# A change to a kernel

A Trainium2 kernel in Tile. Each change is traced through the code before it is run; then its result is given, and at the end why.

## The inputs

From the reference program:

~~~python
D_MODEL = 1024
BATCH = 1
SEQ = 256
DEPTH = 2
SSM_WIDTH = D_MODEL // 4
SSM_GROUP = 16
SSM_GROUPS = SSM_WIDTH // SSM_GROUP
SSM_STATE = 64
HEAD_DIM = 64
DSA_HEADS = (3 * D_MODEL // 8) // HEAD_DIM
DSA_WIDTH = DSA_HEADS * HEAD_DIM
DSA_LATENT = 2 * HEAD_DIM
IDX_HEADS = 4
IDX_DIM = 64
TOPK_MAX = 256
FOX_HEADS = (3 * D_MODEL // 8) // HEAD_DIM
FOX_WIDTH = FOX_HEADS * HEAD_DIM
REL_BUCKETS = 32
REL_MAX_EXACT = 16
REL_MAX_DIST = 128
FFN_HIDDEN = 2816
BLOCK_Q = 128
EPS = 1e-6
NEG = -1e30
IN_SPLITS = (SSM_WIDTH, DSA_WIDTH, DSA_LATENT, IDX_HEADS * IDX_DIM, IDX_DIM, IDX_HEADS,
             FOX_WIDTH, FOX_WIDTH, FOX_WIDTH, FOX_HEADS, D_MODEL, D_MODEL, D_MODEL)
IN_WIDTH = sum(IN_SPLITS)
kernel_name = 'hybrid_s5_dsa_fox_gated_block'
~~~

The reference program's inputs, by name, type and shape:

~~~text
x: float32 [1, 256, 1024]
ffn1_norm: float32 [2, 1024]
ffn1_w_gate: float32 [2, 1024, 2816]
ffn1_w_up: float32 [2, 1024, 2816]
ffn1_w_down: float32 [2, 2816, 1024]
mix_norm: float32 [2, 1024]
w_in: float32 [2, 1024, 5322]
ssm_lambda_re: float32 [2, 16, 64]
ssm_lambda_im: float32 [2, 16, 64]
ssm_log_dt: float32 [2, 16]
ssm_b_re: float32 [2, 16, 64, 16]
ssm_b_im: float32 [2, 16, 64, 16]
ssm_c_re: float32 [2, 16, 16, 64]
ssm_c_im: float32 [2, 16, 16, 64]
ssm_d: float32 [2, 256]
ssm_w_glu: float32 [2, 256, 512]
dsa_kv_norm: float32 [2, 128]
dsa_w_uk: float32 [2, 128, 64]
dsa_w_uv: float32 [2, 128, 64]
rel_bias: float32 [32, 6]
fox_b_f: float32 [2, 6]
w_branch_ssm: float32 [2, 256, 1024]
w_branch_dsa: float32 [2, 384, 1024]
w_branch_fox: float32 [2, 384, 1024]
w_out: float32 [2, 1024, 1024]
ffn2_norm: float32 [2, 1024]
ffn2_w_gate: float32 [2, 1024, 2816]
ffn2_w_up: float32 [2, 1024, 2816]
ffn2_w_down: float32 [2, 2816, 1024]
final_norm: float32 [1024]
~~~

## The kernel

This version passes the check below. Parts that the changes do not touch are left out, as marked.

~~~python
import math
from contextlib import ExitStack
import numpy as np
import concourse.bass as bass
import concourse.tile as tile
from concourse import mybir
F32 = mybir.dt.float32
F32R = mybir.dt.float32r
I32 = mybir.dt.int32
AF = mybir.ActivationFunctionType
OP = mybir.AluOpType
AX = mybir.AxisListType
PSUM = bass.MemoryType.PSUM
DRAM = bass.MemoryType.DRAM
P = 128
T = 256
D = 1024
KT = D // P
F = 2816
FK = F // P
L = 2
H = 6
HD = 64
TOPK = 64
NEG = -1e30
EPS = 1e-6
MAGIC = 12582912.0
U0, QB0, X0, QC0, V0, G0 = 0, 256, 640, 1092, 1860, 2250
CKV, QI, KI, WI, XW = 0, 128, 384, 448, 452
FC, VW = 384, 390
C_FFN1, C_MIX, C_FFN2, C_KV, C_D, C_LRE, C_LIM, C_DT, C_N = 0, 16, 32, 48, 50, 54, 70, 86, 102
ORDER = [("gate", "dsa", 0), ("gate", "dsa", 1), ("gate", "fox", 0), ("gate", "fox", 1), ("gate", "ssm", 0),
         ("branch", "dsa", 0), ("branch", "fox", 0), ("gate", "ssm", 1),
         ("glu", "ssm", 0), ("branch", "ssm", 0), ("branch", "dsa", 1), ("branch", "fox", 1), ("branch", "ssm", 1)]
GATE = {"ssm": 0, "dsa": 1, "fox": 2}
BRANCH_K = {"ssm": 2, "dsa": 3, "fox": 3}
RAW_BUFS = 4
PIECE_BUFS = 4
AHEAD = 3
LATENCY = 0.2
TICK = 1.5
BACKLOG = 2.5
EAGER = 0.0
SLOPE = 0.0
ST_BUFS = 3
SPILL = 0.3, 2.5
def f_chunks():
    return [(c, min(512, F - c)) for c in range(0, F, 512)]
def plan(a):
    units = []
    def add(w, k0, nk, c0, n):
        k = k0
        while k < k0 + nk:
            m = min(2 if len(units) > 1 else 1, k0 + nk - k)
            units.append((w[k * P:(k + m) * P, c0:c0 + n].rearrange("(k p) c -> p k c", p=P), m, n))
            k += m
    def ffn(l, which):
        wg, wu, wd = (a[f"{which}_w_{n}"][l] for n in ("gate", "up", "down"))
        for i, (c0, n) in enumerate(f_chunks()):
            order = [(wg, 0), (wu, 0), (wg, 4), (wu, 4)] if i == 0 else [(wg, 0), (wg, 4), (wu, 0), (wu, 4)]
            for w, k0 in order:
                add(w, k0, 4, c0, n)
        for d in range(2):
            for k0 in range(0, FK, 4):
                add(wd, k0, min(4, FK - k0), d * 512, 512)
    def mix(l):
        w = a["w_in"][l]
        for k0 in (0, 4):
            add(w, k0, 4, X0, XW)
            add(w, k0, 4, U0, 256)
        for c0, n in ((V0, VW), (QB0, 384), (QC0, 512), (QC0 + 512, 256)):
            for k0 in (0, 4):
                add(w, k0, 4, c0, n)
        for kind, name, d in ORDER:
            if kind == "gate":
                for k0 in (0, 4):
                    add(w, k0, 4, G0 + GATE[name] * D + d * 512, 512)
            elif kind == "glu":
                add(a["ssm_w_glu"][l], 0, 2, 0, 512)
            else:
                add(a[f"w_branch_{name}"][l], 0, BRANCH_K[name], d * 512, 512)
        for k0 in (0, 4):
            for d in range(2):
                add(a["w_out"][l], k0, 4, d * 512, 512)
    for l in range(L):
        ffn(l, "ffn1")
        mix(l)
        ffn(l, "ffn2")
    return units
class Clock:
    def __init__(self):
        self.t = dict.fromkeys(("pe", "dve", "act", "pool", "dma"), 0.0)
        self.done = {}
    def ready(self, ap):
        return self.done.get(ap.tensor.name, 0.0)
    def put(self, eng, cost, outs, ins):
        start = max([self.t[eng]] + [self.ready(x) for x in ins])
        self.t[eng] = start + cost
        for x in outs:
            self.done[x.tensor.name] = start + cost + (2.0 if eng == "dma" else LATENCY)
    def late(self, eng, cost, out, src):
        self.t[eng] += 1.0
        self.done[out.tensor.name] = max(self.t[eng], self.ready(src)) + cost + 2.0
    @staticmethod
    def cost(eng, op, out, aps, kw):
        n = 1
        for d in out.shape[1:]:
            n *= d
        if eng == "pe":
            if op == "transpose":
                return 0.107
            return (4 if aps[1].dtype == F32 else 1) * max(n / 2380, out.shape[0] / 1200)
        scalars = sum(x.shape[1:] == (1,) or list(x.shape[1:]) == [1] for x in aps[2:])
        if eng == "act":
            return 0.05 + n / 1200 + 0.045 * scalars + (0.13 if "accum_out" in kw else 0)
        if eng == "pool":
            return 0.14 + n * (2.15e-3 if op == "tensor_tensor" else 3.4e-3 if scalars else 1.15e-3)
        if op == "tensor_tensor_reduce":
            scalars = 0
        if op in ("max", "match_replace"):
            n = max(x.shape[-1] for x in aps)
        fast = op in ("tensor_scalar", "tensor_copy", "memset") and not any("ps_" in x.tensor.name for x in aps)
        return 0.07 + n * (0.52e-3 if fast else 1.04e-3) + 0.06 * scalars
class Engine:
    def __init__(self, eng, name, clock):
        self.eng, self.name, self.clock = eng, name, clock
    def __getattr__(self, op):
        f = getattr(self.eng, op)
        def call(*args, **kw):
            aps = [x for x in list(args) + list(kw.values()) if isinstance(x, bass.AP)]
            if op == "dma_start":
                n = 4
                for d in args[0].shape:
                    n *= d
                if self.name == "sp":
                    self.clock.put("dma", n / 360e3, aps[:1], aps[1:])
                else:
                    self.clock.late(self.name, n / 360e3, aps[0], aps[1])
            elif aps:
                outs = aps[:1] + [x for k, x in kw.items() if k == "accum_out"]
                if op == "tensor_tensor_reduce":
                    outs.append(aps[-1])
                self.clock.put(self.name, Clock.cost(self.name, op, aps[0], aps, kw), outs, aps[1:])
            return f(*args, **kw)
        return call
class Engines:
    def __init__(self, nc, clock):
        self.tensor = Engine(nc.tensor, "pe", clock)
        self.vector = Engine(nc.vector, "dve", clock)
        self.scalar = Engine(nc.scalar, "act", clock)
        self.gpsimd = Engine(nc.gpsimd, "pool", clock)
        self.sync = Engine(nc.sync, "sp", clock)
BANK = "bank"
class Trunk:
    def __init__(self, ctx, tc, a, out):
        self.clock = Clock()
        self.tc, self.nc, self.a, self.out = tc, Engines(tc.nc, self.clock), a, out
        self.ctx = ctx
        nc = self.nc
        pool = lambda **kw: ctx.enter_context(tc.tile_pool(**kw))
        self.const = pool(name="const", bufs=1)
        self.hpool = pool(name="h", bufs=1)
        self.rawp = pool(name="raw", bufs=RAW_BUFS)
        self.piecep = pool(name="piece", bufs=PIECE_BUFS)
        self.small = pool(name="small", bufs=2)
        self.accp = pool(name="acc", bufs=4, space=PSUM)
        self.tp = pool(name="tps", bufs=3, space=PSUM)
        self.yp = pool(name="yps", bufs=1, space=PSUM)
        self.dram = pool(name="scratch", bufs=2, space=DRAM)
        self.tlive, self.tcount = {}, 0
        self.bg, self.wait, self.rank = [], {}, {}
        self.spill = False
        self.units = plan(a)
        self.raw, self.split_tiles = {}, {}
        self.n_dma = self.n_split = self.n_used = 0
    def bank_free(self):
        return self.tcount - 3 not in self.tlive
    def talloc(self):
        i = self.tcount
        assert self.bank_free(), "a scratch bank is still held"
        self.tcount += 1
        t = self.tp.tile([P, 512], F32, tag="t", name="ps_t")
        self.tlive[i] = t
        return i, t
    def bank(self):
        yield BANK
        return self.talloc()
    def tfree(self, i):
        del self.tlive[i]
    def spawn(self, gen, rank=0):
        self.rank[gen] = rank
        self.wait[gen] = None
        self.bg.append(gen)
        self.bg.sort(key=self.rank.get)
        return gen
    def step(self, g):
        self.now = g
        try:
            self.wait[g] = next(g)
        except StopIteration:
            self.bg.remove(g)
    def blocked(self, g):
        w = self.wait[g]
        if w is BANK:
            return not self.bank_free()
        return not w() if callable(w) else w in self.bg
    def when(self, g):
        w = self.wait[g]
        return self.clock.ready(w) if isinstance(w, bass.AP) else 0.0
    def tick(self):
        t = self.clock.t
        now = t["pe"]
        while t["pe"] < now + TICK:
            for g in self.bg:
                if not self.blocked(g) and self.when(g) <= t["pe"] + EAGER and max(t["dve"], t["act"]) <= now + BACKLOG - SLOPE * self.rank[g]:
                    self.step(g)
                    break
            else:
                return
    def finish(self, *gens):
        while any(g in self.bg for g in gens):
            left = [g for g in gens if g in self.bg and not self.blocked(g)]
            left += [g for g in self.bg if g not in gens and not self.blocked(g)]
            assert left, "no generator can go on"
            self.step(min(left, key=lambda g: (g not in gens, self.when(g))))
    def feed_dma(self, upto):
        while self.n_dma < min(upto, len(self.units)):
            ap, nk, n = self.units[self.n_dma]
            t = self.rawp.tile([P, 2, 512], F32, tag="raw", name="raw")
            self.nc.sync.dma_start(t[:, :nk, :n], ap)
            self.raw[self.n_dma] = t
            self.n_dma += 1
    def feed_split(self, upto):
        nc = self.nc
        while self.n_split < min(upto, len(self.units)):
# ... lines 236 to 239 left out
            hi = self.piecep.tile([P, 2, 512], F32R, tag="hi", name="hi")
            lo = self.piecep.tile([P, 2, 512], F32R, tag="lo", name="lo")
# ... lines 242 to 261 left out
    def acc(self, n=2):
        return [self.accp.tile([P, 512], F32, tag="acc", name="ps_acc") for _ in range(n)]
    def mm_tok(self, ps, xs, k0, nk, n, first, last):
        mm = self.nc.tensor.matmul
        for k, hi, lo in self.weights(nk, n):
            k += k0
            xh, xl = xs(k)
            for t in range(2):
                c = slice(t * P, t * P + P)
                mm(ps[t][:, :n], xh[:, c], hi, start=k == first, stop=False)
                mm(ps[t][:, :n], xh[:, c], lo, start=False, stop=False)
                mm(ps[t][:, :n], xl[:, c], hi, start=False, stop=k == last)
                if t == 0:
                    self.tick()
# ... lines 276 to 288 left out
    def hx(self, k):
        hi, lo = self.hT[k // 4]
        return hi[:, k % 4], lo[:, k % 4]
    def ts(self, o, i, s1, s2=None, op0=OP.mult, op1=None, eng=None):
        eng = eng or self.nc.vector
        if op1 is None:
            eng.tensor_scalar(o, i, s1, None, op0=op0)
        else:
            eng.tensor_scalar(o, i, s1, s2, op0=op0, op1=op1)
    def scale_rows(self, o, i, s):
        if self.clock.t["act"] < self.clock.t["dve"]:
            self.nc.scalar.activation(o, i, AF.Copy, scale=s)
        else:
            self.ts(o, i, s)
    def copy(self, o, i):
        if self.clock.t["act"] < self.clock.t["dve"]:
            self.nc.scalar.activation(o, i, AF.Copy)
        else:
            self.nc.vector.tensor_copy(o, i)
    def rsqrt(self, y, v, between=None):
        w = v.shape[1]
        m = self.small.tile([P, 2], F32, tag="rsqm", name="rsqm")[:, :w]
        t = self.small.tile([P, 2], F32, tag="rsqt", name="rsqt")[:, :w]
# ... lines 312 to 321 left out
    def poly(self, q, z, coefs):
        self.ts(q, z, coefs[0])
        for i, c in enumerate(coefs[1:]):
            self.nc.vector.scalar_tensor_tensor(q, q, float(c), z, op0=OP.add, op1=OP.mult)
            if i % 3 == 2:
                yield
# ... lines 328 to 366 left out
    def squares(self, src, ch, ss, ts=(0, 1)):
        for t in ts:
            j = self.small.tile([P, 512], F32, tag="junk", name="junk", bufs=1)
            self.nc.scalar.activation(j, src[:, t, ch * 512:ch * 512 + 512], AF.Square, accum_out=ss[:, t, ch:ch + 1])
        if ch == 0:
            self.ts(ss[:, :, 0], ss[:, :, 0], 1.0 / D, EPS, OP.mult, OP.add)
    def rstd_of(self, ss):
        v = self.small.tile([P, 2], F32, tag="var", name="var")
        r = self.small.tile([P, 2], F32, tag="rstd", name="rstd")
        self.nc.vector.scalar_tensor_tensor(v, ss[:, :, 1], 1.0 / D, ss[:, :, 0], op0=OP.mult, op1=OP.add)
        self.rsqrt(r, v)
        return r
# ... lines 379 to 403 left out
    def new_hT(self, ch):
        return tuple(self.hpool.tile([P, 4, T], F32R, tag=f"h{ch}{n}", name=f"h{ch}{n}") for n in "hl")
# ... lines 406 to 421 left out
    def last_chunk(self, ps, xs):
        nc, x, y = self.nc, self.x, self.y
        mm = nc.tensor.matmul
        tiles = list(self.weights(4, 512))
# ... lines 426 to 435 left out
        def add(t):
            nc.vector.scalar_tensor_tensor(x[:, t, h], ps[t], 0.5, x[:, t, h], op0=OP.mult, op1=OP.add)
            self.squares(x, 1, self.ss, (t,))
        add(0)
        for t in range(2):
            nc.vector.tensor_tensor(y[:, t, h], x[:, t, h], self.fn[:, h], op=OP.mult)
            v = self.small.tile([P, 2], F32, tag="var", name="var")[:, :1]
            r = self.small.tile([P, 2], F32, tag="rstd", name="rstd")[:, :1]
# ... lines 444 to 449 left out
    def new_ss(self):
        self.ss = self.small.tile([P, 2, 2], F32, tag="ss", name="ss")
        self.nexthT = [None, None]
    def ffn(self, nxt):
# ... lines 454 to 457 left out
        with tc.tile_pool(name="ffn", bufs=1) as pool:
            ath = pool.tile([P, FK, T], F32R, name="ath")
            atl = pool.tile([P, FK, T], F32R, name="atl")
# ... lines 461 to 476 left out
            for ci, (c0, n) in enumerate(f_chunks()):
# ... lines 478 to 495 left out
                s = pool.tile([P, 2, 512], F32, tag="s", name="s")
                act = pool.tile([P, 2, 512], F32, tag="act", name="act", bufs=2)
# ... lines 498 to 525 left out
    def mix(self, l, nxt):
# ... lines 527 to 531 left out
        with tc.tile_pool(name="mix", bufs=1) as pool:
            self.mp = pool
            self.wuk = pool.tile([P, P], F32, name="wuk")
            self.wuv = pool.tile([P, HD], F32, name="wuv")
            self.bf = pool.tile([P, H], F32, name="bf")
# ... lines 537 to 547 left out
            rhalf = pool.tile([P, 2], F32, name="rhalf")
            self.ts(rhalf, rstd, 0.5)
            diag = pool.tile([P, 2, P], F32, tag="kd", name="diag")
# ... lines 551 to 555 left out
            rb = pool.tile([P, T], F32, name="rb")
            rb8 = pool.tile([P, T], F32, name="rb8")
# ... lines 558 to 560 left out
            xs = pool.tile([P, 2, XW], F32, tag="bl1", name="xs")
# ... lines 562 to 564 left out
            uT = pool.tile([P, 2, T], F32, name="uT")
            self.scaled(uT, [pu[0]], rb, 2)
            gen_x = self.spawn(self.indexer(l, xs), 2)
            gen_s = self.spawn(self.ssm(l, uT), 4)
            vs = pool.tile([P, 2, VW], F32, name="vs")
            pv = self.acc()
# ... lines 571 to 575 left out
            qbT = pool.tile([P, 3, T], F32, name="qbT")
# ... lines 577 to 581 left out
            qcT = pool.tile([P, 3, T], F32, name="qcT")
            kcT = pool.tile([P, 3, T], F32, name="kcT")
# ... lines 584 to 592 left out
            self.scaled(kcT[:, 1:3], pk, rb, 2)
            gen_f = self.spawn(self.fox(gen_g, qcT, kcT, vs), 3)
            gate, merged, left = {}, [None, None], [3, 3]
            mgens = []
            self.new = [None, None]
            for kind, name, d in ORDER:
                if kind == "gate":
                    g = gate[name, d] = pool.tile([P, 2, 512], F32, tag="gate", name="gate", bufs=5)
# ... lines 601 to 605 left out
                    continue
                if kind == "glu":
                    self.finish(gen_s)
                    self.ssm_T = self.glu()
                    continue
                if name != "ssm":
                    self.finish(*((gen_x,) if name == "dsa" else (gen_g, gen_f)))
                hi, lo = getattr(self, f"{name}_T")
                nk = BRANCH_K[name]
                pb = self.acc()
                self.mm_tok(pb, lambda k: (hi[:, k], lo[:, k]), 0, nk, 512, 0, nk - 1)
                g = gate[name, d]
                left[d] -= 1
                for t in range(2):
# ... lines 620 to 638 left out
    def scaled(self, o, ps, r, n):
        for i in range(0, n, 2):
            m = min(2, n - i)
            self.nc.vector.tensor_tensor(o[:, i:i + m], ps[i // 2][:, :m * T].rearrange("p (k t) -> p k t", t=T),
                                         r.unsqueeze(1).to_broadcast([P, m, T]), op=OP.mult)
    PARTS = ((slice(0, P), 0, P), (slice(P, 384), 1, T))
    def indexer(self, l, xs):
        nc, pool = self.nc, self.mp
        stt = nc.vector.scalar_tensor_tensor
        kd = pool.tile([P, 2, 2, HD], F32, tag="kd", name="kd")
        nc.vector.tensor_copy(kd, xs[:, :, KI:KI + HD].unsqueeze(2).to_broadcast([P, 2, 2, HD]))
        wi = pool.tile([P, 2, 4], F32, name="wi")
# ... lines 651 to 657 left out
        qiT = pool.tile([P, 2, T], F32, name="qiT")
# ... lines 659 to 665 left out
        kiT = pool.tile([P, T], F32, name="kiT")
# ... lines 667 to 669 left out
        score = pool.tile([P, 384], F32, tag="pt1", name="score", bufs=2)
        for h in range(4):
# ... lines 672 to 676 left out
            rel = pool.tile([P, 384], F32, tag="st1", name="rel", bufs=ST_BUFS)
# ... lines 678 to 682 left out
        sc = pool.tile([P, 2], F32, name="sc")
        for t in range(2):
            j = self.small.tile([P, 512], F32, tag="junk", name="junk", bufs=1)
            nc.scalar.activation(j[:, :P], xs[:, t, CKV:CKV + P], AF.Square, accum_out=sc[:, t:t + 1])
        latent = self.spawn(self.latent(l, xs, sc), 1)
        for rd in range(TOPK // 8):
            for c, t, n in self.PARTS:
                m8 = pool.tile([P, 8], F32, tag="m8", name="m8", bufs=2)
# ... lines 691 to 693 left out
        madd = pool.tile([P, 384], F32, name="madd")
        self.ts(madd, score, -2e38, NEG, OP.is_gt, OP.mult)
        def bias(h):
            bm = pool.tile([P, 384], F32, tag="bm", name="bm", bufs=2)
            for c, t, n in self.PARTS:
                nc.gpsimd.tensor_tensor(bm[:, c], madd[:, c], self.biasT[:, h, T - n:], op=OP.add)
            return bm
        yield latent
        yield from self.attend(self.qbT, lambda h, r: self.kdT[r, :], bias, lambda h, t: self.vd[:, t], "1")
    def latent(self, l, xs, sc):
        nc, pool = self.nc, self.mp
        self.ts(sc, sc, 1.0 / P, EPS, OP.mult, OP.add)
        rc = pool.tile([P, 2], F32, name="rc")
        self.rsqrt(rc, sc)
        yield
        cn = pool.tile([P, 2, P], F32, name="cn")
# ... lines 710 to 716 left out
        cT = pool.tile([P, T], F32, name="cT")
# ... lines 718 to 725 left out
        self.kdT = pool.tile([P, T], F32, name="kdT")
        nc.scalar.activation(self.kdT, ps[:, :T], AF.Copy)
        self.vd = pool.tile([P, 2, HD], F32, name="vd")
        nc.scalar.activation(self.vd, ps[:, T:T + P].rearrange("p (t d) -> p t d", t=2), AF.Copy)
        self.tfree(i)
    def attend(self, qT, keys, bias, vals, s):
        nc, pool = self.nc, self.mp
        hi = pool.tile([P, 3, T], F32R, tag=f"bh{s}", name="bh")
        lo = pool.tile([P, 3, T], F32R, tag=f"bl{s}", name="bl")
        setattr(self, "dsa_T" if s == "1" else "fox_T", (hi, lo))
        scored, used = [], [0]
        def scores():
            bm = bias(0)
            for h in range(H):
# ... lines 740 to 747 left out
                x = pool.tile([P, 384], F32, tag=f"st{s}", name="st", bufs=ST_BUFS)
                mn, rs = (pool.tile([P, 2], F32, tag=f"{n}{s}", name=n, bufs=4) for n in ("mn", "rs"))
# ... lines 750 to 757 left out
        for h in range(H):
# ... lines 759 to 761 left out
            ri = pool.tile([P, 2], F32, tag=f"ri{s}", name="ri", bufs=2)
# ... lines 763 to 771 left out
            x = pool.tile([P, 384], F32, tag=f"pt{s}", name="pt", bufs=2)
# ... lines 773 to 790 left out
    def forget(self, l, vs):
        nc, pool = self.nc, self.mp
        tt, stt = nc.vector.tensor_tensor, nc.vector.scalar_tensor_tensor
        tmp = [pool.tile([P, 2, H], F32, name=f"ft{i}") for i in range(6)]
# ... lines 795 to 815 left out
        cum = pool.tile([H, T], F32, name="cum")
        ls = pool.tile([H, T], F32, name="ls")
# ... lines 818 to 820 left out
        scr = self.dram.tile([H, T], F32, name="cumd")
# ... lines 822 to 829 left out
        self.cumq = pool.tile([P, 2, H], F32, name="cumq")
# ... lines 831 to 833 left out
    def spread(self, scr, p):
        n = self.mp.tile([P, 2, T], F32, tag="negcum", name="negcum", bufs=2)
        self.nc.gpsimd.dma_start(n, bass.AP(tensor=scr.tensor, offset=scr.offset + 2 * p * T, ap=[[0, P], [T, 2], [1, T]]))
        return n
    def fox(self, before, qcT, kcT, vs):
# ... lines 839 to 841 left out
        def bias(h):
            if h == 2:
                self.negcum.append(self.spread(self.cumd, 2))
            bm = pool.tile([P, 384], F32, tag="fm", name="fm", bufs=2)
            for c, t, n in self.PARTS:
                nc.gpsimd.tensor_tensor(bm[:, c], self.ccm[:, T - n:], self.cumq[:, t, h:h + 1].to_broadcast([P, n]), op=OP.add)
                nc.gpsimd.tensor_tensor(bm[:, c], bm[:, c], self.negcum[h // 2][:, h % 2, :n], op=OP.add)
            return bm
        yield from self.attend(qcT, lambda h, r: kcT[r, h // 2, :], bias, lambda h, t: vs[:, t, h * HD:h * HD + HD], "2")
    def ssm(self, l, uT):
        nc, pool = self.nc, self.mp
        tt, gt = nc.vector.tensor_tensor, nc.gpsimd.tensor_tensor
        y = self.yp.tile([P, 2, T], F32, tag="y", name="ps_y")
# ... lines 855 to 858 left out
        for c in range(8):
# ... lines 860 to 865 left out
            t1 = pool.tile(two, F32, tag="t1", name="t1")
            t2 = pool.tile(two, F32, tag="t2", name="t2")
            w = pool.tile(two, F32, tag="w", name="w", bufs=2)
# ... lines 869 to 880 left out
            g1 = pool.tile(two, F32, tag="g1", name="g1")
            g2 = pool.tile(two, F32, tag="g2", name="g2")
            hh = pool.tile(two, F32, tag="hh", name="hh", bufs=2)
# ... lines 884 to 895 left out
        v = pool.tile(two, F32, tag="t1", name="v")
        q = pool.tile(two, F32, tag="t2", name="q")
# ... lines 898 to 908 left out
    def halves(self, v):
        hi = self.mp.tile([P, 2, T], F32R, tag="hh", name="ah", bufs=2)
        lo = self.mp.tile([P, 2, T], F32R, tag="w", name="al", bufs=2)
        self.nc.scalar.activation(hi, v, AF.Copy, scale=0.5)
        self.nc.vector.scalar_tensor_tensor(lo, v, 0.5, hi.bitcast(F32), op0=OP.mult, op1=OP.subtract)
        return hi, lo
    def ssm_out(self, y, cx, c, hh):
        r = slice(32 * (c % 4), 32 * (c % 4) + 32)
        for j in range(2):
            self.nc.tensor.matmul(y[r, c // 4, :], cx[j][:, c, :], hh[:, j], start=j == 0, stop=j == 1,
                                  tile_position=(0, 32 * (c % 4)))
    def glu(self):
        nc, pool = self.nc, self.mp
        pz = self.acc()
        self.mm_col(pz, lambda k: (self.geT[0][:, k], self.geT[1][:, k]), 0, 2, 512, 0, 1)
        th = pool.tile([P, 2, T], F32, tag="t2", name="th")
        v = pool.tile([P, 2, T], F32, tag="t1", name="av")
        nc.scalar.activation(th, pz[1].rearrange("p (k t) -> p k t", k=2), AF.Tanh, scale=0.5)
        nc.vector.scalar_tensor_tensor(v, th, 1.0, pz[0].rearrange("p (k t) -> p k t", k=2), op0=OP.add, op1=OP.mult)
        return self.halves(v)
    def prep_once(self, pool, begun):
# ... lines 930 to 932 left out
        W = 16
        t3 = [pool.tile([P, W], F32, name=f"e{i}") for i in range(3)]
        dt = pool.tile([P, W], F32, name="dt")
        lr, li = self.cols[:, C_LRE:C_LRE + W], self.cols[:, C_LIM:C_LIM + W]
        yield from self.exp(dt, self.cols[:, C_DT:C_DT + W], t3)
        x = pool.tile([P, W], F32, name="lrdt")
        tt(x, lr, dt, op=OP.mult)
        self.mag = self.const.tile([P, W], F32, name="mag")
        yield from self.exp(self.mag, x, t3)
        ang = pool.tile([P, 8, W], F32, name="ang")
# ... lines 943 to 947 left out
        self.er = self.const.tile([P, 8, W], F32, name="er")
        self.ei = self.const.tile([P, 8, W], F32, name="ei")
        t4 = [pool.tile([P, 8, W], F32, name=f"sc{i}") for i in range(4)]
        yield from self.sincos(self.ei, self.er, ang, t4)
        nr, ni, den, t = (pool.tile([P, W], F32, name=n) for n in ("nr", "ni", "den", "t16"))
# ... lines 953 to 961 left out
        self.sr = self.const.tile([P, W], F32, name="sr")
        self.si = self.const.tile([P, W], F32, name="si")
# ... lines 964 to 969 left out
    def loads(self, begun):
        yield begun
        self.nc.sync.dma_start(self.ccm, self.a["c_causal"])
        yield
        self.nc.sync.dma_start(self.x, self.a["x"].rearrange("b (t p) d -> p (b t) d", p=P))
    def prep_bias(self, pool, begun):
        nc = self.nc
        yield begun
        oh = pool.tile([32, 384], F32, name="oh")
        rel = pool.tile([32, H], F32, name="relb")
        anti = pool.tile([P, P], F32, name="anti")
# ... lines 981 to 987 left out
        r = pool.tile([H, 384], F32, name="relrow")
        nc.vector.tensor_copy(r, ps[:H, :384])
        self.tfree(i)
        scr = self.dram.tile([H, 384], F32, name="reld")
        nc.gpsimd.dma_start(scr, r)
        toe = pool.tile([P, H, T], F32, name="toe")
# ... lines 994 to 1002 left out
    def prep_layer(self, l, pool, first=None):
# ... lines 1004 to 1006 left out
        self.bx = self.const.tile([P, 2, 2, P], F32, tag="bx", name="bx")
        nc.gpsimd.dma_start(self.bx, a["l_b"][l])
        cT = pool.tile([P, 2, 8, 16], F32, name="cT")
        nc.gpsimd.dma_start(cT, a["l_c"][l])
        self.cx = [self.const.tile([P, 8, 32], F32, tag=f"cx{j}", name="cx") for j in range(2)]
# ... lines 1012 to 1015 left out
        p1, p2 = (pool.tile([P, 8, 16], F32, name=f"cp{j}") for j in range(2))
# ... lines 1017 to 1028 left out
        self.cs = self.const.tile([P, 8, T], F32, tag="cs", name="cs")
        self.sn = self.const.tile([P, 8, T], F32, tag="sn", name="sn")
        nc.gpsimd.memset(self.cs[:, :, 0:1], 1.0)
        nc.gpsimd.memset(self.sn[:, :, 0:1], 0.0)
        tmp = pool.tile([P, 8, P], F32, name="dbl")
# ... lines 1034 to 1046 left out
    def first_T(self, xT, k):
        hi, lo = (n[:, k % 4] for n in self.nexthT[k // 4])
        g = self.cols[:, C_FFN1 + k:C_FFN1 + k + 1]
        self.nc.scalar.activation(hi, xT[:, k], AF.Copy, scale=g)
        self.nc.vector.scalar_tensor_tensor(lo, xT[:, k], g, hi.bitcast(F32), op0=OP.mult, op1=OP.subtract)
    def first_rstd(self, xT, sq):
# ... lines 1053 to 1063 left out
        v = self.small.tile([P, 2], F32, tag="var", name="var")
        self.rstd1 = self.small.tile([P, 2], F32, tag="rstd", name="rstd")
# ... lines 1066 to 1069 left out
    def run(self):
        nc, tc, a = self.nc, self.tc, self.a
        cst = self.const
        self.cols = cst.tile([P, C_N], F32, name="cols")
        nc.sync.dma_start(self.cols, a["l_cols"])
        self.x = cst.tile([P, 2, D], F32, name="x")
        self.ident = cst.tile([P, P], F32, name="ident")
        self.ones = cst.tile([P, P], F32, name="ones")
        nc.vector.memset(self.ones, 1.0)
        warm = cst.tile([P, 1], F32, name="warm")
        nc.scalar.activation(warm, self.ones[:, 0:1], AF.Silu)
        self.ccm = cst.tile([P, T], F32, name="ccm")
        self.biasT = cst.tile([P, H, T], F32, name="biasT")
        self.new_ss()
        self.h_gens, self.s_gens = [], []
        for l in range(L):
            with tc.tile_pool(name="prep", bufs=1) as pp:
                gens = []
                if l == 0:
                    xT = pp.tile([P, KT, T], F32, name="xT")
                    sq = pp.tile([P, KT, T], F32, name="sq")
# ... lines 1091 to 1114 left out
    def late(self, name, shape):
        return self.ctx.enter_context(self.tc.tile_pool(name=name, bufs=1)).tile(shape, F32, name=name + "_t")
def trunk(tc, out, **a):
    with ExitStack() as ctx:
        t = Trunk(ctx, tc, a, out)
        ctx.enter_context(tc.manual_schedule())
        t.run()
def constants():
    p = np.arange(P)
    k = np.arange(T)
    d = np.maximum(255 - np.arange(384), 0)
    big = 16 + (np.log(np.maximum(d, 1).astype(np.float32) / np.float32(16)) / np.float32(math.log(8)) * np.float32(16)).astype(np.int32)
    bucket = np.where(d < 16, d, np.minimum(big, 31))
    return {
        "c_ident": np.eye(P, dtype=np.float32),
        "c_anti": np.ascontiguousarray(np.eye(P, dtype=np.float32)[::-1]),
        "c_causal": np.where(k[None, :] - P > p[:, None], np.float32(NEG), np.float32(0)),
        "c_buckets": (bucket[None, :] == np.arange(32)[:, None]).astype(np.float32),
    }
# ... lines 1134 to 1151 left out
LAID_OUT = ("ffn1_norm", "mix_norm", "ffn2_norm", "dsa_kv_norm", "ssm_d", "ssm_lambda_re", "ssm_lambda_im", "ssm_log_dt",
            "ssm_b_re", "ssm_b_im", "ssm_c_re", "ssm_c_im")
def arguments(inputs):
    return {**{n: v for n, v in inputs.items() if n not in LAID_OUT}, **constants(), **layouts(inputs)}
def kernel(**inputs):
# ... lines 1157 to 1161 left out
    for name, v in arguments(inputs).items():
        v = np.ascontiguousarray(v)
        arrays[f"in_{name}_dram"] = v
        args[name] = nc.dram_tensor(f"in_{name}_dram", v.shape, mybir.dt.from_np(v.dtype), kind="ExternalInput").ap()
    out = nc.dram_tensor("out_0_dram", (1, T, D), F32, kind="ExternalOutput").ap()
# ... lines 1167 to 1171 left out
~~~

## The check

Each version is built for the chip and then run in the instruction-level simulator with its race detector on. The run must end, and the outputs must be finite and agree with the reference within bounds. A version can fail by a data race, a semaphore race, a deadlock, NaN or inf, wrong values, a read of memory that it has not written, or a refusal by the build. The simulator fills memory that was never written with NaN and refuses most reads of bytes that still belong to an earlier tile. Tile gives a tile its slot at its first write; tiles of one tag take their slots in the order in which the code first writes them, while other ready work may be reordered; a deadlock over slots is found when the kernel is built.

## Change 1, to the kernel above

~~~diff
--- before.py
+++ after.py
@@ -31,7 +31,7 @@
 C_FFN1, C_MIX, C_FFN2, C_KV, C_D, C_LRE, C_LIM, C_DT, C_N = 0, 16, 32, 48, 50, 54, 70, 86, 102
 ORDER = [("gate", "dsa", 0), ("gate", "dsa", 1), ("gate", "fox", 0), ("gate", "fox", 1), ("gate", "ssm", 0),
          ("branch", "dsa", 0), ("branch", "fox", 0), ("gate", "ssm", 1),
-         ("glu", "ssm", 0), ("branch", "ssm", 0), ("branch", "dsa", 1), ("branch", "fox", 1), ("branch", "ssm", 1)]
+         ("glu", "ssm", 0), ("branch", "dsa", 1), ("branch", "ssm", 0), ("branch", "fox", 1), ("branch", "ssm", 1)]
 GATE = {"ssm": 0, "dsa": 1, "fox": 2}
 BRANCH_K = {"ssm": 2, "dsa": 3, "fox": 3}
 RAW_BUFS = 4
~~~

### Trace

1. The diff has one hunk. In `ORDER`, `("branch", "dsa", 1)` moves one place forward, ahead of `("branch", "ssm", 0)`. It touches the weight stream built by `plan`, the consumer loop in `mix`, the `acc` PSUM tag (4 buffers), the `gate` tag (5 buffers), and the `left[d]` and `merged[d]` bookkeeping. No shape or pool changes.

2. Does the weight stream still match its consumer? `plan` walks `for kind, name, d in ORDER`, and `mix` walks the same constant. For branches `plan` does `add(a[f"w_branch_{name}"][l], 0, BRANCH_K[name], d * 512, 512)`, and the consumer calls `mm_tok(pb, ..., 0, nk, 512, 0, nk - 1)` with `nk = BRANCH_K[name]`. For dsa 1 that is k = 3, cut into units of 2 and 1; for ssm 0 it is k = 2, one unit. Old order after glu: 2, then 2+1. New order: 2+1, then 2. `weights(nk, n)` is left out, but its counts come from the same entries, so the units are taken in step. The unit count is unchanged, so `raw`, `hi` and `lo` rotate equally.

3. Does the gate ring still hold? Gate allocations in order: dsa0, dsa1, fox0, fox1, ssm0, then ssm1, with `bufs=5`. The sixth, ssm1, needs the slot of the first, dsa0. It comes after `("branch", "dsa", 0)` and `("branch", "fox", 0)` in both orders. dsa0's reader is the dsa 0 branch, which stands before ssm1. After that no gate is allocated in the layer. The next layer's gates come from a new `mix` pool. The moved entry reads `gate["dsa", 1]`, second slot, written long before and not reused.

4. Are the operands of dsa 1 ready at the new place? `self.finish(*((gen_x,) if name == "dsa" else (gen_g, gen_f)))` runs for every non-ssm branch. It already ran at `("branch", "dsa", 0)`, so `gen_x` is finished and `dsa_T` is set by `setattr` in `attend`. The `bh1` and `bl1` tiles are single and are not rewritten.

5. Are the operands of ssm 0 still alive one branch later? `self.ssm_T = self.glu()` returns tiles from `halves`, tags `hh` and `w`, `bufs=2`. A later allocation on those tags could reclaim them. `ssm` is the other printed user, and `self.finish(gen_s)` precedes glu, so its generator has ended. `halves` is also called somewhere in unseen lines, perhaps at the end of `ssm` for `geT`; that precedes glu. ssm 1 reads the same `ssm_T` later still, after dsa 1 and fox 1 in the old order, so the lifetime was already longer than the moved stretch. This closes.

6. What does the merging do? `left[d] -= 1` counts branches per half, starting at `[3, 3]`. Per-half order before: d = 0: dsa, fox, ssm; d = 1: dsa, fox, ssm. After: d = 0: dsa, fox, ssm; d = 1: dsa, fox, ssm. The relative order within each half is identical, so `merged[d]` is started by dsa and completed by ssm in both. Only the interleaving of halves changes: d=0 completes (left 0) after one dsa 1 contribution rather than before any.

7. Does that interleaving share storage? `merged` is a two-entry list indexed by d. The tiles behind it sit in lines 620 to 638, left out. If `merged[1]` is allocated at the first d = 1 branch under a tag shared with something that d = 0 completion uses, an ordering matters. Before: `merged[0]` finishes at ssm 0, and only then does dsa 1 start `merged[1]`. Now both are live during ssm 0. Could they be one slot, or share the gate slot in place? If the product is written into gate tile `g`, then `merged[d]` is `g` of dsa d: gate slots 0 and 1, distinct, but ssm1 would take slot 0. With `bufs=5`, ssm1 reclaiming dsa0's slot while `merged[0]` still lives until ssm 0 would already deadlock or refuse in the passing order, so `merged[0]` is not in dsa0's gate slot unless dsa 0 and fox 0 are folded into fox0's gate. fox0's gate is slot 2 and not reclaimed; then `merged[1]` sits in slot 1 or 3, also not reclaimed. With gate-based storage both are disjoint. A separate single-buffer tag would be the bad case; it cannot be read.

8. Could that bad case be narrowed? `self.new = [None, None]` and the `nexthT` pair are per-half lists, and `merged` too. w_out units come `for k0 in (0, 4): for d in range(2)`, so the d = 0 half as K range 0..3 is consumed after all branches. In the old order the completed half 0 must therefore persist in some form, transposed or not, while half 1 accumulates. A generator spawned at `left[0] == 0` (`mgens`) reads `merged[0]` and runs in the background during dsa 1, fox 1 and ssm 1. With `merged[1]` written at once by dsa 1 before, a one-slot tag would make the DVE wait on that generator's release, so two slots or distinct tiles are the natural reading, though the lines are unseen.

9. PSUM and TensorE. `acc` takes 2 of 4 banks per branch. Glu takes 2, dsa 1 takes 2, ssm 0 reuses glu's pair. Glu's pair is read by the Tanh and by the `scalar_tensor_tensor` on `pz[0]`, issued before dsa 1. dsa 1's pair is drained by its merge before fox 1 claims it. Bank dependencies are Tile's. For the branches every group opens with `start=k == first`, one group per full bank.

10. Does the scratch-bank protocol stall? `talloc` asserts `bank_free()`, and background generators yield `BANK` first. mgens for half 0 starts one branch later, with fox 1 and ssm 1 still ticking; a leftover is drained by `finish`, which steps unblocked generators. Nothing is removed from what frees banks.

11. Forecast: the shift is a consistent reordering read from one constant by both producer and consumer. The riskiest new access is dsa 1's write of `merged[1]` while `merged[0]` is unfinished; the list indexed by d and the reasoning over gate slots support it, without the omitted lines confirming it. A pass is expected, with a slot deadlock as the residual.

Verdict before the run: it passes the check (chance of passing: 83 in 100).

### Result

The version passed the check.

## Why change 1 passed

A near version deadlocked:

~~~text
DeadlockException: Deadlock detected!
Tile gate_3566 (needed by I-3654, InstActivation from kernel.py::142) is waiting for a slot of tag 'gate' (without tag= or offset=, a tile's tag is its name) of pool 'mix' (bufs=5); all of that tag's slots are held by gate_2625, gate_2786, gate_2893, gate_3064, gate_3297.
Tile raw_3662 (needed by I-3663, InstDMACopy from kernel.py::142) is waiting for a slot of tag 'raw' (without tag= or offset=, a tile's tag is its name) of pool 'raw' (bufs=4); all of that tag's slots are held by raw_3573, raw_3596, raw_3617, raw_3640.
[cut]
~~~

From that version to this one:

~~~diff
--- before.py
+++ after.py
@@ -30,5 +30,7 @@
 FC, VW = 384, 390
 C_FFN1, C_MIX, C_FFN2, C_KV, C_D, C_LRE, C_LIM, C_DT, C_N = 0, 16, 32, 48, 50, 54, 70, 86, 102
-ORDER = [('gate', 'dsa', 0), ('gate', 'dsa', 1), ('gate', 'fox', 0), ('gate', 'fox', 1), ('gate', 'ssm', 0), ('branch', 'dsa', 0), ('branch', 'dsa', 1), ('gate', 'ssm', 1), ('branch', 'fox', 0), ('glu', 'ssm', 0), ('branch', 'ssm', 0), ('branch', 'fox', 1), ('branch', 'ssm', 1)]
+ORDER = [("gate", "dsa", 0), ("gate", "dsa", 1), ("gate", "fox", 0), ("gate", "fox", 1), ("gate", "ssm", 0),
+         ("branch", "dsa", 0), ("branch", "fox", 0), ("gate", "ssm", 1),
+         ("glu", "ssm", 0), ("branch", "dsa", 1), ("branch", "ssm", 0), ("branch", "fox", 1), ("branch", "ssm", 1)]
 GATE = {"ssm": 0, "dsa": 1, "fox": 2}
 BRANCH_K = {"ssm": 2, "dsa": 3, "fox": 3}
~~~

The place most easily broken is the `gate` ring: six gates per layer against `bufs=5`. The sixth, `("gate", "ssm", 1)`, needs a gate released before it. The line that provides this is `("branch", "dsa", 0), ("branch", "fox", 0), ("gate", "ssm", 1),`, and the change leaves it as it was. The moved entry stands behind it, where no gate is allocated any more.

The near version puts `('branch', 'dsa', 1)` before that gate and `('branch', 'fox', 0)` after it. The message reports one further gate waiting, with all five slots held. Two dsa branches therefore freed nothing. Likely the dsa gate serves as the running sum `merged[d]` and lives on, while the fox branch is what gives its gate back; the merging lines are left out. The fox 0 branch stood behind the waiting gate, and the weight stream stopped as well: `raw_3662` waits with all four `raw` slots held.

The rest holds because `plan` and `mix` walk the same `ORDER`, the order within each half stays dsa, fox, ssm, and `gen_x` is already finished at `("branch", "dsa", 0)`. The rule, that a tile needs a free slot of its tag at its first write, comes from the section on the check and the message.

On a chip. No chip run of this version is shown, and a pass in the simulator leaves that open.

The trace in hindsight. The pass was reached with a wrong account of the gate ring. Step 3's remark that after ssm1 no gate is allocated in the layer decides it.

Step 3 is false in "needs the slot of the first, dsa0": in the near run the dsa 0 branch precedes the waiting gate, yet all five slots are held; the slot freed in the passing order is likely fox0's. Step 7 is likely false in "would already deadlock or refuse in the passing order, so `merged[0]` is not in dsa0's gate slot": another freed slot can serve ssm1, so the conclusion does not follow. Its "fox0's gate is slot 2 and not reclaimed" is likely false for the same reason.

Step 9's "one group per full bank" fits the branches of `mm_tok` but not glu, whose banks are read as two blocks of T columns each and whose `mm_col` is left out. Steps 7, 8 and 10 rest on left-out merge lines or guesses. The pass settles the doubt about both halves being live during ssm 0.

To carry over. When a schedule list is reordered, count the live tiles of each ring at every allocation and ask which earlier entry really releases one, since an entry that reads a tile may keep it as an accumulator; a move behind the last allocation leaves that count alone.
